# A change to a kernel

A Trainium2 kernel in Tile. Each change is traced through the code before it is run; then its result is given, and at the end why.

## The inputs

From the reference program:

~~~python
D_MODEL = 1024
BATCH = 1
SEQ = 512
DEPTH = 1
SSD_EXPAND = 2
D_INNER = SSD_EXPAND * D_MODEL
SSD_HEAD_DIM = 64
SSD_HEADS = D_INNER // SSD_HEAD_DIM
SSD_GROUPS = 8
D_STATE = 128
SSD_CONV = 4
SSD_CHUNK = 128
SSD_CONV_DIM = D_INNER + 2 * SSD_GROUPS * D_STATE
SSD_NORM_GROUP = D_INNER // SSD_GROUPS
ATTN_WINDOWS = (128, 512, 2048)
ATTN_DILATIONS = (1, 4, 16)
ATTN_N_GROUPS = 3
ATTN_HEADS_PER_GROUP = 8
ATTN_HEAD_DIM = 64
ATTN_BLOCK = 128
ATTN_WIDTH = ATTN_N_GROUPS * ATTN_HEADS_PER_GROUP * ATTN_HEAD_DIM
ATTN_OUT = ATTN_HEADS_PER_GROUP * ATTN_HEAD_DIM
D_FF = 2816
FFN_CONV = 3
EPS = 1e-6
IN_WIDTHS = (D_INNER, SSD_CONV_DIM, SSD_HEADS, ATTN_WIDTH, ATTN_WIDTH, ATTN_WIDTH, D_MODEL, D_MODEL)
IN_SPLITS = tuple(sum(IN_WIDTHS[:i + 1]) for i in range(len(IN_WIDTHS) - 1))
D_IN_PROJ = sum(IN_WIDTHS)
kernel_name = 'hybrid_ssd_dilated_attn_block'
_drawn_inputs = setup_inputs
def setup_inputs(seed: int = 0) -> dict:
    key = jax.random.key(seed)
    ks = jax.random.split(key, 20)
    f32 = jnp.float32
    def dense(k, shape, fan_in):
        return jax.random.normal(k, shape, f32) * fan_in ** -0.5
    def gain(k, shape):
        return 1.0 + 0.05 * jax.random.normal(k, shape, f32)
    x = jax.random.normal(ks[0], (BATCH, SEQ, D_MODEL), f32)
    norm1_g = gain(ks[1], (DEPTH, D_MODEL))
    w_in = dense(ks[2], (DEPTH, D_MODEL, D_IN_PROJ), D_MODEL)
    ssd_conv_w = dense(ks[3], (DEPTH, SSD_CONV, SSD_CONV_DIM), SSD_CONV)
    ssd_conv_b = 0.02 * jax.random.normal(ks[4], (DEPTH, SSD_CONV_DIM), f32)
    dt0 = jnp.exp(jax.random.uniform(ks[5], (DEPTH, SSD_HEADS), f32, math.log(1e-3), math.log(1e-1)))
    dt_bias = dt0 + jnp.log(-jnp.expm1(-dt0))
    a_log = jnp.log(jax.random.uniform(ks[6], (DEPTH, SSD_HEADS), f32, 1.0, 16.0))
    d_skip = 1.0 + 0.1 * jax.random.normal(ks[7], (DEPTH, SSD_HEADS), f32)
    ssd_norm_g = gain(ks[8], (DEPTH, D_INNER))
    w_ssd_proj = dense(ks[9], (DEPTH, D_INNER, D_MODEL), D_INNER)
    q_norm_g = gain(ks[10], (DEPTH, ATTN_HEAD_DIM))
    k_norm_g = gain(ks[11], (DEPTH, ATTN_HEAD_DIM))
    w_attn_proj = dense(ks[12], (DEPTH, ATTN_OUT, D_MODEL), ATTN_OUT)
    w_out = dense(ks[13], (DEPTH, D_MODEL, D_MODEL), D_MODEL)
    norm2_g = gain(ks[14], (DEPTH, D_MODEL))
    w_up = dense(ks[15], (DEPTH, D_MODEL, 2 * D_FF), D_MODEL)
    ffn_conv_w = dense(ks[16], (DEPTH, FFN_CONV, 2 * D_FF), FFN_CONV)
    ffn_conv_b = 0.02 * jax.random.normal(ks[17], (DEPTH, 2 * D_FF), f32)
    w_down = dense(ks[18], (DEPTH, D_FF, D_MODEL), D_FF)
    return {'x': x, 'norm1_g': norm1_g, 'w_in': w_in, 'ssd_conv_w': ssd_conv_w, 'ssd_conv_b': ssd_conv_b,
            'dt_bias': dt_bias, 'a_log': a_log, 'd_skip': d_skip, 'ssd_norm_g': ssd_norm_g,
            'w_ssd_proj': w_ssd_proj, 'q_norm_g': q_norm_g, 'k_norm_g': k_norm_g,
            'w_attn_proj': w_attn_proj, 'w_out': w_out, 'norm2_g': norm2_g, 'w_up': w_up,
            'ffn_conv_w': ffn_conv_w, 'ffn_conv_b': ffn_conv_b, 'w_down': w_down}
def setup_inputs(seed=0):
    import zlib
    import numpy as np
    out = dict(_drawn_inputs(seed))
    spreads = {}
    factors = {'ssd_conv_b': 3.782, 'q_norm_g': 8.0, 'k_norm_g': 8.0, 'ffn_conv_b': 4.343}
    for name, (base, spread) in spreads.items():
        noise = np.random.default_rng([zlib.crc32(name.encode()), seed]).standard_normal(out[name].shape)
        drawn = base * np.exp(spread * noise) if base else spread * noise
        out[name] = __import__('jax').numpy.asarray(drawn.astype(out[name].dtype))
    for name, factor in factors.items():
        out[name] = (out[name] * factor).astype(out[name].dtype)
    return out
~~~

## The kernel

This version passes the check below.

~~~python
from contextlib import ExitStack
import concourse.bass as bass
import concourse.tile as tile
from concourse import mybir
from concourse.masks import make_identity
from concourse._compat import with_exitstack
F32 = mybir.dt.float32
F32R = mybir.dt.float32r
AF = mybir.ActivationFunctionType
ALU = mybir.AluOpType
AX = mybir.AxisListType
PSUM = bass.MemoryType.PSUM
DRAM = bass.MemoryType.DRAM
P = 128
S = 512
NT = S // P
D = 1024
KD = D // P
EPS = 1e-6
NEG = -1.0e30
LAG, PVLAG, QLAG = 2, 2, 4
LW = (3, 0, 0)
COMB = 11
G0, G1, GN = (2, 1, 1, 1), (5, 2, 4, 2), (7, 2, 2)
G2W, YL = 4, 3
NL = (1, 3, 2, 1)
Z0, XS0, B0, C0, DT0 = 0, 2048, 4096, 5120, 6144
Q0, K0, V0, GS0, GA0 = 6176, 7712, 9248, 10784, 11808
DFF = 2816
NF = DFF // P
@with_exitstack
def kernel_body(
    ctx: ExitStack,
    tc: tile.TileContext,
    x, norm1_g, w_in, ssd_conv_w, ssd_conv_b, dt_bias, a_log, d_skip, ssd_norm_g,
    w_ssd_proj, q_norm_g, k_norm_g, w_attn_proj, w_out, norm2_g, w_up,
    ffn_conv_w, ffn_conv_b, w_down, out,
):
    nc = tc.nc
    x, out = x[0], out[0]
    w_in, w_ssd_proj, w_attn_proj, w_out, w_up, w_down = (
        w[0] for w in (w_in, w_ssd_proj, w_attn_proj, w_out, w_up, w_down))
    def stt(o, a, s, b, op0, op1):
        nc.vector.scalar_tensor_tensor(o, a, s, b, op0=op0, op1=op1)
    def pool(name, side="left", bufs=1):
        return tc.tile_pool(name=name, bufs=bufs, side=side, reuse_waits="tile")
    cp = ctx.enter_context(pool("const"))
    wp = ctx.enter_context(pool("weights"))
    pp = ctx.enter_context(tc.tile_pool(name="psum", bufs=1, space=PSUM))
    dp = ctx.enter_context(tc.tile_pool(name="dram", bufs=1, space=DRAM))
    def bank(tag, name):
        return pp.tile([P, 512], F32, tag=tag, name=name, bufs={"mm": 4, "tr": 2, "aux": 2}[tag])
    def chan_piece(w, c0, n, k0=0, nk=KD):
        return w[k0 * P:(k0 + nk) * P, c0:c0 + n].rearrange("(k p) c -> p k c", p=P)
    pieces = []
    for g in range(3):
        for c0 in ((V0, Q0, K0) if g < 2 else (Q0, K0, V0)):
            pieces += [chan_piece(w_in, c0 + g * 512, 512, k, 2) for k in range(0, KD, 2)]
    for g in range(8):
        pieces += [chan_piece(w_in, c, P) for c in (
            B0 + g * P, C0 + g * P, XS0 + g * 256, XS0 + g * 256 + P, Z0 + g * 256, Z0 + g * 256 + P)]
    pieces += [chan_piece(w_in, c0 + m * P, P) for c0 in (GS0, GA0) for m in range(KD)]
    pieces += [chan_piece(w_attn_proj, m * 256, 256, 0, 4) for m in range(4)]
    pieces += [chan_piece(w_ssd_proj, m * 512, 512, k, 2) for m in range(2) for k in range(0, 16, 2)]
    pieces += [chan_piece(w_out, n * 512, 512, k, 2) for n in range(2) for k in range(0, KD, 2)]
    pieces += [chan_piece(w_up, i * DFF + m * P, P) for m in range(NF) for i in range(2)]
    pieces += [chan_piece(w_down, n * 512, 512, k, 2) for n in range(2) for k in range(0, NF, 2)]
    raws, made = [], []
    used = [0]
    def load_piece():
        n = len(raws)
        raw = wp.tile([P, pieces[n].shape[1], pieces[n].shape[2]], F32, tag="raw", name=f"raw{n}", bufs=3)
        nc.sync.dma_start(raw, pieces[n])
        raws.append(raw)
    def make_piece():
        n = len(made)
        if n == len(pieces):
            return
        if n == len(raws):
            load_piece()
        raw, shape = raws[n], list(raws[n].shape)
        hi = wp.tile(shape, F32R, tag="whi", name=f"whi{n}", bufs=3)
        lo = wp.tile(shape, F32R, tag="wlo", name=f"wlo{n}", bufs=3)
        nc.scalar.copy(hi, raw)
        nc.vector.tensor_sub(lo, raw, hi.bitcast(F32))
        made.append((hi, lo))
    def prefetch(n=2):
        while len(made) < min(used[0] + n, len(pieces)):
            make_piece()
    def next_piece(ahead=1):
        i = used[0]
        used[0] += 1
        while len(made) < min(i + 1 + ahead, len(pieces)):
            make_piece()
        return made[i]
    sides = []
    def tick():
        for s in list(sides):
            if s[1] > 0:
                s[1] -= 1
                continue
            try:
                s[1] = (next(s[0]) or 1) - 1
            except StopIteration:
                sides.remove(s)
    def start(gen, wait=0):
        sides.append([gen, wait])
    def finish():
        while sides:
            tick()
    def mm_chan(ps, w, xh, xl, c=0, n=P, nk=KD, t0=0, nt=S, ticks=True, lo_first=False):
        hi, lo = w
        i, total = 0, 3 * nk
        for a, b in ((hi, xh), (lo, xh), (hi, xl)) if lo_first else ((hi, xh), (hi, xl), (lo, xh)):
            for k in range(nk):
                nc.tensor.matmul(ps[:, t0:t0 + nt], a[:, k, c:c + n], b[:, k, t0:t0 + nt],
                                 start=(i == 0), stop=(i == total - 1))
                i += 1
                if ticks and i == 12 and total > 12:
                    prefetch()
                    tick()
    ctx.enter_context(tc.manual_schedule(engines={mybir.EngineType.PE}))
    ident = cp.tile([P, P], F32, tag="ident", name="ident")
    make_identity(nc, ident)
    ones = cp.tile([P, P], F32, tag="ones", name="ones")
    nc.vector.memset(ones, 1.0)
    ones_r = cp.tile([P, 1], F32R, tag="ones_r", name="ones_r")
    nc.vector.tensor_copy(ones_r, ones[:, 0:1])
    nhalf = cp.tile([P, 1], F32, tag="nhalf", name="nhalf")
    nc.vector.memset(nhalf, -0.5)
    epsb = cp.tile([P, 1], F32, tag="epsb", name="epsb")
    nc.vector.memset(epsb, EPS)
    triu = cp.tile([P, P], F32, tag="triu", name="triu")
    nc.gpsimd.affine_select(out=triu, in_=ones, pattern=[[1, P]], compare_op=ALU.is_ge,
                            fill=0.0, base=0, channel_multiplier=-1)
    tril = cp.tile([P, P], F32, tag="tril", name="tril")
    nc.gpsimd.affine_select(out=tril, in_=ones, pattern=[[-1, P]], compare_op=ALU.is_ge,
                            fill=0.0, base=0, channel_multiplier=1)
    sc = cp.tile([P, 376], F32, tag="sc", name="sc")
    CW, CB, GS, FB, QG, DB, FW = 0, 128, 168, 192, 236, 238, 239
    qkg = sc[:, 372:374]
    dsk = cp.tile([P, 16], F32, tag="dsk", name="dsk")
    dtb = cp.tile([64, 1], F32, tag="dtb", name="dtb")
    nc.gpsimd.memset(dtb, 0.0)
    acs = cp.tile([P, NT, 32], F32, tag="acs", name="acs")
    dtt = cp.tile([P, NT, 32], F32, tag="dtt", name="dtt")
    dtd = cp.tile([P, NT, 32], F32, tag="dtd", name="dtd")
    cdec = cp.tile([P, NT, 32], F32, tag="cdec", name="cdec")
    wd2 = cp.tile([P, KD, 64], F32R, tag="wd2", name="wd2")
    scr_a = dp.tile([32, S], F32, tag="scr_a", name="scr_a")
    scr_e = dp.tile([32, S], F32, tag="scr_e", name="scr_e")
    stat = dp.tile([S, 3, 16], F32, tag="stat", name="stat")
    scr_v = dp.tile([8, S], F32, tag="scr_v", name="scr_v")
    scr_r = dp.tile([8, S], F32, tag="scr_r", name="scr_r")
    scr_f = dp.tile([24, S], F32, tag="scr_f", name="scr_f")
    comb_cm = pool("comb")
    comb = comb_cm.__enter__()
    hT_cm = pool("hT")
    hT = hT_cm.__enter__()
    hh = hT.tile([P, KD, S], F32R, tag="hh", name="hh")
    hl = hT.tile([P, KD, S], F32R, tag="hl", name="hl")
    ap_cm = pool("attn_out", side="right")
    ap = ap_cm.__enter__()
    ah = ap.tile([P, 4, S], F32R, tag="ah", name="ah")
    al = ap.tile([P, 4, S], F32R, tag="al", name="al")
    yp_cm = pool("ssd_y", side="right")
    yp = yp_cm.__enter__()
    ysb = yp.tile([P, 16, S], F32, tag="ysb", name="ysb")
    def wide(b):
        return ysb[:, b:b + 2, :].rearrange("p a b -> p (a b)")
    def rstd(ss, rs, n):
        nc.vector.tensor_scalar(ss, ss, 1.0 / n, EPS, op0=ALU.mult, op1=ALU.add)
        return nc.gpsimd.tensor_tensor(rs, ss, nhalf.broadcast_to(tuple(ss.shape)) if ss.shape[1] > 1 else nhalf, op=ALU.pow)
    def transpose_half(hn, t, half, name, oh, ol):
        ps = bank("tr", f"tr_{name}{t}_{half}")
        for k in range(4):
            kk = half * 4 + k
            nc.tensor.transpose(ps[:, k * P:(k + 1) * P], hn[:, kk * P:(kk + 1) * P], ident)
        p3 = ps.rearrange("p (k t) -> p k t", k=4)
        o = (slice(None), slice(half * 4, half * 4 + 4), slice(t * P, (t + 1) * P))
        nc.scalar.copy(oh[o], p3)
        return lambda: nc.vector.tensor_sub(ol[o], p3, oh[o].bitcast(F32))
    gbr = ysb[0:1, 14:16, :].rearrange("p a b -> p (a b)")
    nc.sync.dma_start(gbr, norm1_g)
    for t in range(NT):
        nc.sync.dma_start(wide(2 * t), x[t * P:(t + 1) * P, :])
        if t < 2:
            load_piece()
    def warm(n, name):
        ps = bank("tr", f"ps_warm{name}")
        for i in range(n):
            nc.tensor.matmul(ps[:, :P], ones, ones, start=True, stop=True)
    gb1 = []
    def gain(i):
        ps = bank("aux", f"ps_gb{i}")
        nc.tensor.matmul(ps, ones[0:1, :], gbr[:, i * 512:(i + 1) * 512], start=True, stop=True)
        gb1.append(ps)
    warm(4, "a")
    gain(0)
    gain(1)
    rs1, rest, marks = {}, {}, {}
    def first_norm(t):
        xt = wide(2 * t)
        ss = cp.tile([P, 1], F32, tag="ss", name=f"ss_{t}", bufs=4)
        rs1[t] = cp.tile([P, 1], F32, tag="rs", name=f"rs_{t}", bufs=4)
        nc.scalar.activation(wide(12), xt, AF.Square, accum_out=ss)
        marks["pow"] = rstd(ss, rs1[t], D)
    def first_scale(t, half):
        c = slice(half * 512, (half + 1) * 512)
        xt = wide(2 * t)[:, c]
        stt(xt, xt, rs1[t], gb1[half], ALU.mult, ALU.mult)
    def first_t(t, half):
        rest[t, half] = transpose_half(wide(2 * t), t, half, "x", hh, hl)
    def first_l(t, half):
        rest[t, half]()
    def params():
        r1, r2, r3, r4 = (ysb[:n, 12, i * P:(i + 1) * P] for i, n in enumerate((128, 111, 88, 44)))
        dskr = ysb[:, 13, 0:32]
        nc.sync.dma_start(r1, ssd_conv_w[0].rearrange("k (b p) -> (k b) p", p=P))
        o = 0
        for v, n in ((ssd_conv_b, 32), (norm1_g, 8), (ssd_norm_g, 16), (norm2_g, 8), (ffn_conv_b, 44)):
            nc.sync.dma_start(r2[o:o + n, :], v[0].rearrange("(b p) -> b p", p=P))
            o += n
        for j, v in enumerate((q_norm_g, k_norm_g)):
            for i in range(2):
                nc.sync.dma_start(r2[o + j:o + j + 1, i * 64:(i + 1) * 64], v)
        nc.sync.dma_start(r2[o + 2:o + 3, 0:32], dt_bias)
        nc.sync.dma_start(r3, ffn_conv_w[0, 0:2].rearrange("k (b p) -> (k b) p", p=P))
        nc.sync.dma_start(r4, ffn_conv_w[0, 2].rearrange("(b p) -> b p", p=P))
        nc.sync.dma_start(dskr, d_skip[0].partition_broadcast(P))
        yield 3
        ps = bank("tr", "ps_sc")
        o = 0
        for r, n in ((r1, 128), (r2, 111), (r3, 88), (r4, 44)):
            nc.tensor.transpose(ps[:, o:o + n], r, ident[:n, :n])
            o += n
        nc.vector.tensor_copy(sc[:, :371], ps[:, :371])
        with tc.issue_after(marks["pow"].ins):
            nc.gpsimd.tensor_scalar(qkg[:, 0:1], sc[:, QG:QG + 1], 0.125, None, op0=ALU.mult)
            nc.gpsimd.tensor_copy(qkg[:, 1:2], sc[:, QG + 1:QG + 2])
            nc.gpsimd.tensor_copy(dtb[0:32], sc[0:32, DB:DB + 1])
            for i in range(2):
                c = slice(i * 64, (i + 1) * 64)
                nc.gpsimd.tensor_copy(dsk[c, :], dskr[c].rearrange("p (b i) -> p i b", i=2)[:, i, :])
    def time_steps():
        def small(i):
            return ysb[:, 13, i * P:(i + 1) * P] if i < 4 else ysb[:, 15, (i - 4) * P:(i - 3) * P]
        wdt = ysb[:, 14, 0:256].rearrange("p (k c) -> p k c", k=KD)
        nc.sync.dma_start(wdt, chan_piece(w_in, DT0, 32))
        abc = cp.tile([P, 32], F32, tag="abc", name="abc")
        nc.sync.dma_start(abc, a_log[0].partition_broadcast(P))
        yield 8
        with tc.issue_after(marks["pow"].ins):
            nc.gpsimd.tensor_copy(wd2[:, :, 0:32], wdt)
            nc.gpsimd.tensor_sub(wd2[:, :, 32:64], wdt, wd2[:, :, 0:32].bitcast(F32))
        with tc.issue_after(marks["v"].ins):
            nc.scalar.activation(abc, abc, AF.Exp)
        yield 1
        ps = bank("aux", "ps_dt")
        for i, h in enumerate((hh, hl)):
            for k in range(KD):
                nc.tensor.matmul(ps[:64, :], wd2[:, k, :], h[:, k, :],
                                 start=(i == 0 and k == 0), stop=(i == 1 and k == KD - 1))
        dtr = ysb[0:64, 12, :]
        nc.scalar.activation(dtr, ps[:64, :], AF.Identity, bias=dtb, scale=1.0)
        yield 1
        ps = bank("aux", "ps_dtT")
        for c in range(NT):
            nc.tensor.transpose(ps[:, c * 64:(c + 1) * 64], dtr[:, c * P:(c + 1) * P], ident[:64, :64])
        v, e, r, s_, s2, h = (small(i) for i in range(6))
        dt4 = ps[:, :256].rearrange("p (c i h) -> p i c h", c=NT, i=2)
        v3 = v.rearrange("p (c h) -> p c h", c=NT)
        nc.vector.tensor_copy(v3, dt4[:, 1])
        nc.vector.tensor_add(v3, v3, dt4[:, 0])
        stt(e, v, -1.0, v, ALU.mult, ALU.max)
        nc.scalar.activation(e, e, AF.Exp, scale=-1.0)
        yield 1
        nc.vector.tensor_scalar(r, e, 2.0, None, op0=ALU.add)
        nc.vector.reciprocal(r, r)
        nc.vector.tensor_mul(s_, e, r)
        nc.vector.tensor_mul(s2, s_, s_)
        nc.vector.tensor_scalar(h, s2, 1.0 / 17, None, op0=ALU.mult)
        yield 1
        for d in (15, 13, 11, 9, 7, 5, 3):
            stt(h, h, 1.0 / d, s2, ALU.add, ALU.mult)
        stt(h, h, 1.0, s_, ALU.add, ALU.mult)
        yield 1
        nc.vector.tensor_scalar(v, v, 0.0, None, op0=ALU.max)
        dt2 = dtt.rearrange("p c h -> p (c h)")
        stt(dt2, h, 2.0, v, ALU.mult, ALU.add)
        av = small(6)
        stt(av.rearrange("p (c h) -> p c h", c=NT), dtt, -1.0, abc.unsqueeze(1).broadcast_to((P, NT, 32)),
            ALU.mult, ALU.mult)
        yield 1
        ps = bank("aux", "ps_acs")
        nc.tensor.matmul(ps[:, 0:P], triu, av, start=True, stop=True)
        nc.tensor.matmul(ps[:, P:2 * P], ones, av, start=True, stop=True)
        acs2 = acs.rearrange("p c h -> p (c h)")
        nc.vector.tensor_copy(acs2, ps[:, 0:P])
        nc.scalar.activation(cdec.rearrange("p c h -> p (c h)"), ps[:, P:2 * P], AF.Exp)
        dd, ea = small(1), small(2)
        nc.vector.tensor_sub(dd, ps[:, P:2 * P], acs2)
        nc.vector.tensor_scalar(dd, dd, 0.0, None, op0=ALU.min)
        nc.scalar.activation(dd, dd, AF.Exp)
        nc.vector.tensor_mul(dtd.rearrange("p c h -> p (c h)"), dt2, dd)
        nc.scalar.activation(ea, acs2, AF.Exp)
        yield 2
        ps = bank("aux", "ps_acsT")
        nc.tensor.transpose(ps[:, 0:P], acs2, ident)
        nc.tensor.transpose(ps[:, P:2 * P], ea, ident)
        at = ysb[:, 14, 256:512].rearrange("p (j l) -> p j l", j=2)
        nc.vector.tensor_copy(at, ps[:, :2 * P].rearrange("p (j l) -> p j l", j=2))
        for j, scr in enumerate((scr_a, scr_e)):
            for c in range(NT):
                nc.sync.dma_start(scr[:, c * P:(c + 1) * P], at[c * 32:(c + 1) * 32, j, :])
    start(params(), 1)
    start(time_steps(), 6)
    aa_cm = pool("attn_a", side="right")
    aa = aa_cm.__enter__()
    ab_cm = pool("attn_b", side="right")
    ab = ab_cm.__enter__()
    mneg = aa.tile([P, 3, P], F32, tag="mneg", name="mneg")
    def masks():
        for j, src in enumerate((triu, tril)):
            nc.vector.tensor_scalar(mneg[:, j, :], src, -NEG, NEG, op0=ALU.mult, op1=ALU.add)
        res4 = aa.tile([P, 4], F32, tag="res4", name="res4")
        nc.vector.reduce_sum(res4, ident.rearrange("p (a b) -> p b a", b=4), axis=AX.X)
        nc.vector.tensor_mul(mneg[:, 2, :].rearrange("p (a b) -> p a b", b=4),
                             tril.rearrange("p (a b) -> p a b", b=4),
                             res4.unsqueeze(1).broadcast_to((P, 32, 4)))
        nc.vector.tensor_scalar(mneg[:, 2, :], mneg[:, 2, :], -NEG, NEG, op0=ALU.mult, op1=ALU.add)
        yield 1
    start(masks(), 3)
    kz = aa.tile([P, 4, 2, S], F32, tag="kz", name="kz")
    nc.gpsimd.memset(kz[64:128, :, 0, :], 0.0)
    nc.gpsimd.memset(kz[0:64, :, 1, :], 0.0)
    vts = [(aa, ab)[i].tile([P, NT, 512], F32, tag=f"vt{i}", name=f"vt{i}") for i in range(2)]
    qts = [(aa, ab)[i].tile([P, 4, S], F32, tag=f"qt{i}", name=f"qt{i}") for i in range(2)]
    sts = [comb.tile([P, NT, 2, 8], F32, tag=f"st{g}", name=f"st{g}") for g in range(3)]
    def tok(g, k, b, h):
        if g == 0:
            return h[:, k, b * P:(b + 1) * P]
        return h[:, k, :].rearrange("p (i q) -> p q i", q=4)[:, b, :]
    def proj_tok(g, name, fin, first=False):
        pss = [bank("mm", f"ps_{name}{b}") for b in range(NT)]
        def part(b, kq, w):
            for j, (w, xx) in enumerate(((w[0], hh), (w[0], hl), (w[1], hh))):
                for k in range(2):
                    nc.tensor.matmul(pss[b], tok(g, kq * 2 + k, b, xx), w[:, k, :],
                                     start=(kq == 0 and j == 0 and k == 0),
                                     stop=(kq == 3 and j == 2 and k == 1))
        if first:
            used[0] = 2
            with tc.manual_schedule(engines={mybir.EngineType.DVE, mybir.EngineType.Activation}):
                first_norm(0)
                warm(3, "b")
                first_scale(0, 0)
                make_piece()
                first_norm(1)
                first_t(0, 0)
                warm(2, "c")
                first_scale(0, 1)
                first_l(0, 0)
                part(0, 0, made[0])
                first_scale(1, 0)
                make_piece()
                first_norm(2)
                first_t(1, 0)
                first_scale(2, 0)
                first_norm(3)
                part(0, 1, made[1])
                first_l(1, 0)
                first_t(2, 0)
                first_scale(3, 0)
                part(1, 0, made[0])
                part(1, 1, made[1])
                first_t(0, 1)
                first_l(2, 0)
                first_t(3, 0)
                first_scale(1, 1)
                part(2, 0, made[0])
                part(2, 1, made[1])
                first_l(3, 0)
                first_l(0, 1)
                first_t(1, 1)
                first_scale(2, 1)
                make_piece()
                part(3, 0, made[0])
                first_scale(3, 1)
                first_l(1, 1)
                part(3, 1, made[1])
                first_t(2, 1)
                part(0, 2, made[2])
                first_t(3, 1)
                first_l(2, 1)
                part(1, 2, made[2])
                first_l(3, 1)
                make_piece()
                part(2, 2, made[2])
                part(3, 2, made[2])
                used[0] = 3
        for kq in range(3 if first else 0, 4):
            w = next_piece()
            for b in range(NT):
                part(b, kq, w)
                if kq == 3:
                    fin(b, pss[b])
                if b == 1:
                    prefetch()
                if b % 2:
                    tick()
    def norm_heads(which, g, b, ps):
        nm = f"{which}_{g}_{b}"
        qr = ab.tile([P, 512], F32, tag="qr", name=f"qr{nm}", bufs=4)
        nc.scalar.copy(qr, ps)
        sq = ab.tile([P, 512], F32, tag="qsq", name=f"qsq{nm}", bufs=1)
        nc.scalar.activation(sq, qr, AF.Square)
        ss = ab.tile([P, 8], F32, tag="qss", name=f"qss{nm}", bufs=4)
        nc.vector.reduce_sum(ss, sq.rearrange("p (h d) -> p h d", h=8), axis=AX.X)
        rs = ab.tile([P, 8], F32, tag="qrs", name=f"qrs{nm}", bufs=4)
        rstd(ss, rs, 64)
        def later():
            q3 = qr.rearrange("p (h d) -> p h d", h=8)
            nc.vector.tensor_mul(q3, q3, rs.unsqueeze(2).broadcast_to((P, 8, 64)))
            yield 1
            ps = bank("tr", f"ps_tq{nm}")
            for j in range(4):
                nc.tensor.transpose(ps[:, j * P:(j + 1) * P], qr[:, j * P:(j + 1) * P], ident)
            p3 = ps.rearrange("p (j t) -> p j t", j=4)
            bs = slice(b * P, (b + 1) * P)
            if which == 0:
                nc.scalar.activation(qts[g % 2][:, :, bs], p3, AF.Copy, scale=qkg[:, 0:1])
            else:
                nc.scalar.activation(kz[0:64, :, 0, bs], p3[0:64], AF.Copy, scale=qkg[0:64, 1:2])
                nc.vector.tensor_scalar(kz[64:128, :, 1, bs], p3[64:128], qkg[64:128, 1:2], None, op0=ALU.mult)
        start(later(), QLAG)
    pv = {}
    def chain(g, j, b, nb):
        nm = f"{g}_{j}_{b}"
        qt, vt, st = qts[g % 2], vts[g % 2], sts[g]
        nk = 2 if (g == 0 and b > 0) else 1
        n = nk * P
        k0 = (b - nk + 1) * P
        w = nb * 2 * n
        ps = bank("aux", f"ps_s{nm}")
        for i in range(nb):
            nc.tensor.matmul(ps[:, i * 2 * n:(i + 1) * 2 * n], qt[:, j, (b + i) * P:(b + i + 1) * P],
                             kz[:, j, :, k0 + i * P:k0 + i * P + n], start=True, stop=True)
        s = aa.tile([P, 512], F32, tag="s", name=f"s{nm}", bufs=3)
        s3 = s[:, :w].rearrange("p (r k) -> p r k", k=n)
        mk = mneg[:, 2] if g == 2 else mneg[:, 2 - nk:2].rearrange("p a k -> p (a k)")
        nc.vector.tensor_add(s3, ps[:, :w].rearrange("p (r k) -> p r k", k=n),
                             mk.unsqueeze(1).broadcast_to((P, 2 * nb, n)))
        nc.vector.reduce_max(st[:, b:b + nb, 0, 2 * j:2 * j + 2], s3.rearrange("p (b h) k -> p b h k", h=2),
                             axis=AX.X, negate=True)
        for i in range(nb):
            for h in range(2):
                nc.scalar.activation(s3[:, 2 * i + h], s3[:, 2 * i + h], AF.Exp, bias=st[:, b + i, 0, 2 * j + h:2 * j + h + 1],
                                     accum_out=st[:, b + i, 1, 2 * j + h:2 * j + h + 1])
        yield LAG
        pst = bank("tr", f"ps_pt{nm}")
        for o in range(0, w, P):
            nc.tensor.transpose(pst[:, o:o + P], s[:, o:o + P], ident)
        pt = aa.tile([P, 512], F32, tag="pt", name=f"pt{nm}", bufs=3)
        nc.scalar.copy(pt[:, :w], pst[:, :w])
        yield PVLAG
        if b == 0:
            pv[g, j] = bank("aux", f"ps_pv{g}_{j}")
        pso = pv[g, j]
        for i in range(nb):
            for h in range(2):
                for kb in range(nk):
                    o = ((i * 2 + h) * nk + kb) * P
                    nc.tensor.matmul(pso[h * 64:(h + 1) * 64, (b + i) * P:(b + i + 1) * P],
                                     vt[:, b + i - nk + 1 + kb, (2 * j + h) * 64:(2 * j + h + 1) * 64],
                                     pt[:, o:o + P], start=(kb == 0), stop=(kb == nk - 1))
        if b + nb == NT:
            o = ysb[:, 4 + 4 * g + j, :]
            if g == 0:
                nc.vector.tensor_copy(o, pso)
            else:
                nc.vector.tensor_copy(o.rearrange("p (i q) -> p q i", q=4), pso.rearrange("p (q i) -> p q i", q=4))
            if j == 3:
                for c in range(NT):
                    dst = (stat[c * P:(c + 1) * P, g, :] if g == 0 else
                           stat.rearrange("(i q) g s -> q i g s", q=4)[c, :, g, :])
                    nc.sync.dma_start(dst, st[:, c].rearrange("p a h -> p (a h)"))
                if g == 2:
                    start(combine(), COMB)
    def launch(g):
        nb = 1 if g == 0 else 2
        for j in range(4):
            for b in range(0, NT, nb):
                start(chain(g, j, b, nb))
                yield 1
    def combine():
        st = comb.tile([P, NT, 3, 2, 8], F32, tag="cst", name="cst")
        nc.sync.dma_start(st, stat.rearrange("(t p) g (a h) -> p t g a h", p=P, a=2))
        yield 1
        mx = comb.tile([P, NT, 8], F32, tag="mx", name="mx")
        nc.vector.tensor_tensor(mx, st[:, :, 0, 0, :], st[:, :, 1, 0, :], op=ALU.min)
        nc.vector.tensor_tensor(mx, mx, st[:, :, 2, 0, :], op=ALU.min)
        f = comb.tile([P, NT, 3, 8], F32, tag="f", name="f")
        for g in range(3):
            nc.vector.tensor_sub(f[:, :, g, :], mx, st[:, :, g, 0, :])
        nc.scalar.activation(f, f, AF.Exp)
        den = comb.tile([P, NT, 8], F32, tag="den", name="den")
        tmp = comb.tile([P, NT, 3, 8], F32, tag="tmp", name="tmp")
        for g in range(3):
            nc.vector.tensor_mul(tmp[:, :, g, :], f[:, :, g, :], st[:, :, g, 1, :])
        nc.vector.tensor_add(den, tmp[:, :, 0, :], tmp[:, :, 1, :])
        nc.vector.tensor_add(den, den, tmp[:, :, 2, :])
        nc.vector.reciprocal(den, den)
        for g in range(3):
            nc.vector.tensor_mul(f[:, :, g, :], f[:, :, g, :], den)
        yield 2
        ps = bank("tr", "ps_fT")
        for t in range(NT):
            nc.tensor.transpose(ps[:24, t * P:(t + 1) * P], f[:, t].rearrange("p g h -> p (g h)"), ident)
        ft = comb.tile([24, S], F32, tag="ft", name="ft")
        nc.vector.tensor_copy(ft, ps[:24, :])
        nc.sync.dma_start(scr_f, ft)
        yield 2
        fbs = {}
        def load(j, g):
            fbs[j, g] = comb.tile([P, S], F32, tag="fb", name=f"fb{j}_{g}", bufs=3)
            for i in range(2):
                r = g * 8 + 2 * j + i
                nc.sync.dma_start(fbs[j, g][i * 64:(i + 1) * 64, :], scr_f[r, :].partition_broadcast(64))
        for g in range(3):
            load(0, g)
        yield 2
        for j in range(4):
            acc = ysb[:, 4 + j, :]
            for g in range(3):
                num = ysb[:, 4 + 4 * g + j, :]
                nc.vector.tensor_mul(num, num, fbs[j, g])
                if g > 0:
                    nc.vector.tensor_add(acc, acc, num)
                if j < 3:
                    load(j + 1, g)
            nc.scalar.copy(ah[:, j, :], acc)
            yield 1
            nc.vector.tensor_sub(al[:, j, :], acc, ah[:, j, :].bitcast(F32))
            yield 1
    for g in range(3):
        def keep_v(b, ps):
            marks["v"] = nc.scalar.copy(vts[g % 2][:, b, :], ps)
        def proj_v():
            proj_tok(g, f"v{g}_", keep_v, g == 0)
        if g < 2:
            proj_v()
        for which in (0, 1):
            proj_tok(g, f"qk{which}{g}_", lambda b, ps: norm_heads(which, g, b, ps))
        start(launch(g), QLAG + LW[g])
        if g == 2:
            proj_v()
    sa_cm = pool("ssd_a")
    late = {}
    def conv4(ps, blk, acc):
        nc.scalar.activation(acc, ps, AF.Identity, bias=sc[:, CB + blk:CB + blk + 1],
                             scale=sc[:, CW + 96 + blk:CW + 97 + blk])
        for sh in (1, 2, 3):
            i = CW + (3 - sh) * 32 + blk
            stt(acc[:, sh:], ps[:, :S - sh], sc[:, i:i + 1], acc[:, sh:], ALU.mult, ALU.add)
    decay = {}
    def load_decay(g):
        if g < 8:
            hs = slice(4 * g, 4 * g + 4)
            bc = late["b"].tile([P, 4, S], F32, tag="bc", name=f"bc_{g}", bufs=2)
            nc.sync.dma_start(bc, scr_a[hs, :].partition_broadcast(P))
            eb = late["b"].tile([P, 2, S], F32, tag="eb", name=f"eb_{g}", bufs=2)
            for i in range(2):
                nc.sync.dma_start(eb[i * 64:(i + 1) * 64],
                                  scr_e[hs, :].rearrange("(b i) l -> i b l", i=2)[i].partition_broadcast(64))
            decay[g] = bc, eb
    def ssd_side(g, bct, xst, zs, at):
        sp = late["b"]
        def T(tag, shape, bufs=1):
            return sp.tile(shape, F32, tag=tag, name=f"{tag}_{g}", bufs=bufs)
        hs = slice(4 * g, 4 * g + 4)
        mt, eb = decay[g]
        m4 = mt.rearrange("p h (c l) -> p h c l", c=NT)
        nc.vector.tensor_sub(m4, acs[:, :, hs].rearrange("p c h -> p h c").unsqueeze(3).broadcast_to((P, 4, NT, P)), m4)
        yield 1
        nc.scalar.activation(mt, mt, AF.Relu)
        nc.scalar.activation(mt, mt, AF.Exp, scale=-1.0)
        yield at["cb"]
        cbm = T("cbm", [P, NT, P])
        ps = bank("aux", f"ps_cb{g}")
        for c in range(NT):
            cs = slice(c * P, (c + 1) * P)
            nc.tensor.matmul(ps[:, cs], bct[:, 0, cs], bct[:, 1, cs], start=True, stop=True)
        nc.vector.tensor_mul(cbm, ps.rearrange("p (c l) -> p c l", c=NT),
                             triu.unsqueeze(1).broadcast_to((P, NT, P)))
        btok = T("btok", [P, 3, P])
        ps = bank("tr", f"ps_bt{g}")
        for c in range(3):
            nc.tensor.transpose(ps[:, c * P:(c + 1) * P], bct[:, 0, c * P:(c + 1) * P], ident)
        nc.scalar.copy(btok.rearrange("p c n -> p (c n)"), ps[:, :3 * P])
        yield 1
        nc.vector.tensor_mul(m4, m4, cbm.unsqueeze(1).broadcast_to((P, 4, NT, P)))
        yield at["x"]
        xdt = T("xdt", [P, NT, 4, 64])
        xdc = T("xdc", [P, 3, 4, 64])
        for hf in range(2):
            ps = bank("tr", f"ps_xt{g}_{hf}")
            for c in range(2):
                for j in range(2):
                    o = c * 256 + j * P
                    t0 = (2 * hf + c) * P
                    nc.tensor.transpose(ps[:, o:o + P], xst[:, j, t0:t0 + P], ident)
            p4 = ps.rearrange("p (c h d) -> p c h d", c=2, h=4)
            cc = slice(2 * hf, 2 * hf + 2)
            nc.vector.tensor_mul(xdt[:, cc], p4, dtt[:, cc, hs].unsqueeze(3).broadcast_to((P, 2, 4, 64)))
            n = 2 - hf
            cc = slice(2 * hf, 2 * hf + n)
            nc.vector.tensor_mul(xdc[:, cc], p4[:, :n], dtd[:, cc, hs].unsqueeze(3).broadcast_to((P, n, 4, 64)))
            yield 1
        prev = T("prev", [P, 3, 4, 64])
        pst = [bank("aux", f"ps_st{g}_{i}") for i in range(2)]
        sts = [pst[c // 2][:, c % 2 * 256:c % 2 * 256 + 256] for c in range(3)]
        for c in range(3):
            nc.tensor.matmul(sts[c], btok[:, c, :], xdc[:, c].rearrange("p h d -> p (h d)"),
                             start=True, stop=True)
        for c in range(3):
            p3 = sts[c].rearrange("p (h d) -> p h d", h=4)
            if c == 0:
                nc.vector.tensor_copy(prev[:, 0], p3)
            else:
                nc.vector.tensor_mul(prev[:, c], prev[:, c - 1],
                                     cdec[:, c, hs].unsqueeze(2).broadcast_to((P, 4, 64)))
                nc.vector.tensor_add(prev[:, c], prev[:, c], p3)
        yield at["y"]
        sq = T("sq", [P, 2, S])
        for j in range(2):
            b = 2 * g + j
            y = ysb[:, b, :]
            psy = bank("aux", f"ps_y{g}_{j}")
            for c in range(NT):
                cs = slice(c * P, (c + 1) * P)
                for i in range(2):
                    nc.tensor.matmul(psy[i * 64:(i + 1) * 64, cs], xdt[:, c, 2 * j + i, :],
                                     mt[:, 2 * j + i, cs], start=True, stop=True)
            pso = bank("aux", f"ps_o{g}_{j}")
            for c in range(1, NT):
                cs = slice(c * P, (c + 1) * P)
                nc.tensor.matmul(pso[:, cs], prev[:, c - 1, 2 * j:2 * j + 2, :].rearrange("p h d -> p (h d)"),
                                 bct[:, 1, cs], start=True, stop=True)
            stt(y, xst[:, j, :], dsk[:, b:b + 1], psy, ALU.mult, ALU.add)
            nc.vector.tensor_mul(sq[:, j, P:], pso[:, P:], eb[:, j, P:])
            nc.vector.tensor_add(y[:, P:], y[:, P:], sq[:, j, P:])
            nc.vector.tensor_mul(y, y, zs[:, j, :])
            nc.scalar.activation(sq[:, j, :], y, AF.Square)
            yield YL - j
        load_decay(g + 2)
        nc.gpsimd.tensor_add(sq[:, 0, :], sq[:, 0, :], sq[:, 1, :])
        yield NL[0]
        sr = sp.tile([P, 2, S], F32R, tag="sr", name=f"sr_{g}", bufs=1)
        nc.scalar.copy(sr[:, 0, :], sq[:, 0, :])
        nc.gpsimd.tensor_sub(sr[:, 1, :], sq[:, 0, :], sr[:, 0, :].bitcast(F32))
        yield NL[1]
        ps = bank("aux", f"ps_n{g}")
        nc.tensor.matmul(ps[0:1, :], ones_r, sr[:, 0, :], start=True, stop=False)
        nc.tensor.matmul(ps[0:1, :], ones_r, sr[:, 1, :], start=False, stop=True)
        vv = T("vv", [1, S])
        nc.scalar.activation(vv, ps[0:1, :], AF.Identity, bias=epsb[0:1], scale=1.0 / 256)
        nc.sync.dma_start(scr_v[g], vv)
        yield NL[2]
        rv = T("rv", [P, NT], 2)
        nc.sync.dma_start(rv, scr_v[g].rearrange("(p c) -> p c", c=NT))
        yield NL[3]
        nc.gpsimd.tensor_tensor(rv, rv, nhalf.broadcast_to((P, NT)), op=ALU.pow)
        nc.sync.dma_start(scr_r[g].rearrange("(p c) -> p c", c=NT), rv)
    def silus(*tiles):
        for o in tiles:
            nc.scalar.activation(o, o, AF.Silu)
        yield 1
    normal = dict(zip(("cb", "x", "y"), GN))
    tiles = {}
    def branch_tiles(g):
        tiles[g] = [late["a"].tile([P, 2, S], F32, tag=t, name=f"{t}_{g}", bufs=2) for t in ("bct", "xst", "zs")]
        return tiles[g]
    for g in range(8):
        if g > 1:
            branch_tiles(g)
        if g > 1:
            start(ssd_side(g, *tiles[g], normal), G2W if g == 2 else 0)
        banks = []
        for i in range(6):
            w = next_piece()
            banks.append(bank("mm", f"ps_ssd{g}_{i}"))
            mm_chan(banks[i], w, hh, hl)
            if (g, i) == (0, 1):
                ab_cm.__exit__(None, None, None)
                late["a"] = sa_cm.__enter__()
                branch_tiles(0)
            if (g, i) != (0, 0):
                bct, xst, zs = tiles[g]
                for k in ((0, 1) if (g, i) == (0, 1) else (i,)):
                    if k < 2:
                        conv4(banks[k], 16 + 8 * k + g, bct[:, k, :])
                    elif k < 4:
                        conv4(banks[k], 2 * g + k - 2, xst[:, k - 2, :])
                    else:
                        nc.scalar.copy(zs[:, k - 4, :], banks[k])
            if i % 2 and g > 0:
                start(silus(tiles[g][i // 2]), 1)
            tick()
            if (g, i) == (0, 4):
                assert not any(s[0].__name__ in ("chain", "launch") for s in sides)
                aa_cm.__exit__(None, None, None)
                sb_cm = pool("ssd_b", side="right")
                late["b"] = sb_cm.__enter__()
                load_decay(0)
                load_decay(1)
                start(ssd_side(0, *tiles[0], dict(zip(("cb", "x", "y"), G0))), G0[3])
            if (g, i) == (0, 5):
                start(ssd_side(1, *branch_tiles(1), dict(zip(("cb", "x", "y"), G1))), G1[3])
                start(silus(*tiles[0]), 1)
    def gate(m, o):
        w = next_piece()
        ps = bank("mm", f"ps_gate{m}")
        mm_chan(ps, w, hh, hl)
        nc.scalar.activation(o, ps, AF.Sigmoid)
        tick()
    early = [late["a"].tile([P, 2, S], F32, tag=t, name=f"{t}_gate", bufs=2) for t in ("bct", "xst", "zs")]
    for m in range(6):
        gate(m, early[m // 2][:, m % 2, :])
    finish()
    sb_cm.__exit__(None, None, None)
    gp_cm = pool("gates", side="right")
    gp = gp_cm.__enter__()
    gt = gp.tile([P, 16, S], F32, tag="gt", name="gt")
    for i in range(3):
        nc.gpsimd.tensor_copy(gt[:, 2 * i:2 * i + 2, :], early[i])
    sa_cm.__exit__(None, None, None)
    for m in range(6, 16):
        if m < 14:
            g = m - 6
            rr = gp.tile([P, S], F32, tag="rr", name=f"rr{g}", bufs=2)
            nc.sync.dma_start(rr, scr_r[g].partition_broadcast(P))
            for b in (2 * g, 2 * g + 1):
                stt(ysb[:, b, :], ysb[:, b, :], sc[:, GS + b:GS + b + 1], rr, ALU.mult, ALU.mult)
        gate(m, gt[:, m, :])
    for m2 in range(4):
        w = next_piece()
        for j in range(2):
            m = 2 * m2 + j
            ps = bank("mm", f"ps_ap{m}")
            mm_chan(ps, w, ah, al, c=j * P, nk=4)
            nc.vector.tensor_mul(gt[:, 8 + m, :], gt[:, 8 + m, :], ps)
    hT_cm.__exit__(None, None, None)
    comb_cm.__exit__(None, None, None)
    mp_cm = pool("merged")
    mp = mp_cm.__enter__()
    mh = mp.tile([P, KD, S], F32R, tag="mh", name="mh")
    ml = mp.tile([P, KD, S], F32R, tag="ml", name="ml")
    with pool("ysplit") as sp:
        splits = {}
        def split_y(n):
            if n not in splits and n < 16:
                splits[n] = []
                for k in range(2):
                    b = (n % 8) * 2 + k
                    yh = sp.tile([P, S], F32R, tag="yh", name=f"yh{n}_{k}", bufs=6)
                    yl = sp.tile([P, S], F32R, tag="yl", name=f"yl{n}_{k}", bufs=6)
                    nc.scalar.copy(yh, ysb[:, b, :])
                    nc.vector.tensor_sub(yl, ysb[:, b, :], yh.bitcast(F32))
                    splits[n].append((yh, yl))
            return splits.get(n)
        for m4 in range(2):
            pss = [bank("mm", f"ps_sp{m4}_{j}") for j in range(4)]
            for k2 in range(8):
                hi, lo = next_piece()
                ys = split_y(8 * m4 + k2)
                split_y(8 * m4 + k2 + 1)
                for j in range(4):
                    if j == 2:
                        prefetch()
                    cs = slice(j * P, (j + 1) * P)
                    for i, (w, xi) in enumerate(((hi, 0), (hi, 1), (lo, 0))):
                        for k in range(2):
                            nc.tensor.matmul(pss[j], w[:, k, cs], ys[k][xi],
                                             start=(k2 == 0 and i == 0 and k == 0),
                                             stop=(k2 == 7 and i == 2 and k == 1))
            for j in range(4):
                m = m4 * 4 + j
                nc.vector.tensor_mul(gt[:, m, :], gt[:, m, :], pss[j])
                nc.vector.tensor_add(gt[:, m, :], gt[:, m, :], gt[:, 8 + m, :])
                nc.scalar.copy(mh[:, m, :], gt[:, m, :])
                nc.vector.tensor_sub(ml[:, m, :], gt[:, m, :], mh[:, m, :].bitcast(F32))
    gp_cm.__exit__(None, None, None)
    yp_cm.__exit__(None, None, None)
    ap_cm.__exit__(None, None, None)
    x1_cm = pool("x1", side="right")
    x1p = x1_cm.__enter__()
    x1 = x1p.tile([P, NT, D], F32, tag="x1", name="x1")
    h2h = x1p.tile([P, KD, S], F32R, tag="h2h", name="h2h")
    h2l = x1p.tile([P, KD, S], F32R, tag="h2l", name="h2l")
    nc.sync.dma_start(x1, x.rearrange("(t p) d -> p t d", p=P))
    def mm_tok(xh, xl, nk, name, fin, last):
        pss = [bank("mm", f"ps_{name}{b}") for b in range(NT)]
        def part(b, k0, w):
            for j, (ww, xx) in enumerate(((w[0], xh), (w[0], xl), (w[1], xh))):
                for k in range(2):
                    nc.tensor.matmul(pss[b], xx[:, k0 + k, b * P:(b + 1) * P], ww[:, k, :],
                                     start=(k0 == 0 and j == 0 and k == 0),
                                     stop=(k0 == nk - 2 and j == 2 and k == 1))
        for k0 in range(0, nk - 2 * last, 2):
            w = next_piece()
            for b in range(NT):
                part(b, k0, w)
                if b == 1:
                    prefetch()
        ws = [next_piece(0) for i in range(last)]
        def ending(b):
            for i, w in enumerate(ws):
                part(b, nk - 2 * last + 2 * i, w)
            return pss[b]
        if fin is None:
            return ending
        prefetch(1)
        for b in range(NT):
            fin(b, ending(b))
    np_cm = pool("norm2", side="right")
    n2 = np_cm.__enter__()
    gb2 = n2.tile([P, D], F32, tag="gb2", name="gb2")
    nc.sync.dma_start(gb2, norm2_g[0].partition_broadcast(P))
    sums = n2.tile([P, NT, 2], F32, tag="sums", name="sums")
    def add_x1(nh, b, ps):
        cs = slice(nh * 512, (nh + 1) * 512)
        nc.vector.tensor_add(x1[:, b, cs], x1[:, b, cs], ps)
        junk = n2.tile([P, 512], F32, tag="junk", name=f"junk{nh}_{b}", bufs=2)
        nc.scalar.activation(junk, x1[:, b, cs], AF.Square, accum_out=sums[:, b, nh:nh + 1])
    rs2, hn2, rest2 = {}, {}, {}
    def second_norm(b):
        ss = n2.tile([P, 1], F32, tag="ss2", name=f"ss2_{b}", bufs=4)
        rs2[b] = n2.tile([P, 1], F32, tag="rs2", name=f"rs2_{b}", bufs=4)
        nc.vector.tensor_add(ss, sums[:, b, 0:1], sums[:, b, 1:2])
        rstd(ss, rs2[b], D)
        hn2[b] = n2.tile([P, D], F32, tag="hn", name=f"hn{b}", bufs=2)
    def second_scale(b, half):
        c = slice(half * 512, (half + 1) * 512)
        stt(hn2[b][:, c], x1[:, b, c], rs2[b], gb2[:, c], ALU.mult, ALU.mult)
    def second_t(b):
        for half in range(2):
            rest2[b, half] = transpose_half(hn2[b], b, half, "h", h2h, h2l)
    mm_tok(mh, ml, KD, "wo0_", lambda b, ps: add_x1(0, b, ps), 1)
    ending = mm_tok(mh, ml, KD, "wo1_", None, 2)
    with tc.manual_schedule(engines={mybir.EngineType.DVE, mybir.EngineType.Activation}):
        prefetch(1)
        add_x1(1, 0, ending(0))
        second_norm(0)
        second_scale(0, 0)
        add_x1(1, 1, ending(1))
        second_scale(0, 1)
        second_norm(1)
        second_scale(1, 0)
        ps = ending(2)
        second_t(0)
        add_x1(1, 2, ps)
        second_scale(1, 1)
        second_norm(2)
        rest2[0, 0]()
        rest2[0, 1]()
        second_scale(2, 0)
        ps = ending(3)
        second_t(1)
        add_x1(1, 3, ps)
        second_scale(2, 1)
        rest2[1, 0]()
        rest2[1, 1]()
        second_norm(3)
        up0 = [bank("mm", f"ps_u0_{i}") for i in range(2)]
        wu = [next_piece()]
        mm_chan(up0[0], wu[0], h2h, h2l, nt=256, ticks=False, lo_first=True)
        second_scale(3, 0)
        second_scale(3, 1)
        second_t(2)
        wu.append(next_piece(0))
        rest2[2, 0]()
        rest2[2, 1]()
        mm_chan(up0[1], wu[1], h2h, h2l, nt=256, ticks=False)
        prefetch(1)
        second_t(3)
        rest2[3, 0]()
        rest2[3, 1]()
        for i in range(2):
            mm_chan(up0[i], wu[i], h2h, h2l, t0=256, nt=256, ticks=False, lo_first=True)
    ff_cm = pool("ffn")
    act_cm = pool("act")
    def conv3(ps, blk, name):
        acc = late["f"].tile([P, S], F32, tag="facc", name=f"facc{name}", bufs=3)
        nc.scalar.activation(acc, ps, AF.Identity, bias=sc[:, FB + blk:FB + blk + 1],
                             scale=sc[:, FW + 88 + blk:FW + 89 + blk])
        for sh in (1, 2):
            i = FW + (2 - sh) * 44 + blk
            stt(acc[:, sh:], ps[:, :S - sh], sc[:, i:i + 1], acc[:, sh:], ALU.mult, ALU.add)
        return acc
    for m in range(NF):
        blocks = up0 if m == 0 else [bank("mm", f"ps_u{m}_{i}") for i in range(2)]
        if m == 0:
            np_cm.__exit__(None, None, None)
            mp_cm.__exit__(None, None, None)
            late["f"] = ff_cm.__enter__()
            late["act"] = act_cm.__enter__()
            act_h = late["act"].tile([P, NF, S], F32R, tag="acth", name="acth")
            act_l = late["act"].tile([P, NF, S], F32R, tag="actl", name="actl")
        for i in range(2):
            if m > 0:
                mm_chan(blocks[i], next_piece(), h2h, h2l)
            acc = conv3(blocks[i], m + NF * i, f"{m}_{i}")
            if i == 0:
                nc.scalar.activation(acc, acc, AF.Silu)
                gate_acc = acc
            else:
                nc.vector.tensor_mul(acc, acc, gate_acc)
                nc.scalar.copy(act_h[:, m, :], acc)
                nc.vector.tensor_sub(act_l[:, m, :], acc, act_h[:, m, :].bitcast(F32))
    def store(nh):
        def fin(b, ps):
            cs = slice(nh * 512, (nh + 1) * 512)
            nc.vector.tensor_add(x1[:, b, cs], x1[:, b, cs], ps)
            nc.sync.dma_start(out[b * P:(b + 1) * P, cs], x1[:, b, cs])
        return fin
    for nh in range(2):
        mm_tok(act_h, act_l, NF, f"wd{nh}_", store(nh), 2)
    act_cm.__exit__(None, None, None)
    ff_cm.__exit__(None, None, None)
    x1_cm.__exit__(None, None, None)
_INS = ['x', 'norm1_g', 'w_in', 'ssd_conv_w', 'ssd_conv_b', 'dt_bias', 'a_log', 'd_skip', 'ssd_norm_g',
        'w_ssd_proj', 'q_norm_g', 'k_norm_g', 'w_attn_proj', 'w_out', 'norm2_g', 'w_up',
        'ffn_conv_w', 'ffn_conv_b', 'w_down']
_OUTS = [((1, 512, 1024), 'float32')]
def kernel(**inputs):
    import numpy as _np
    import concourse.bacc as _bacc
    import concourse.tile as _tile
    from concourse import mybir as _mybir
    from concourse.bass_utils import run_bass_kernel_spmd as _run
    nc = _bacc.Bacc("TRN2", target_bir_lowering=False, num_devices=1)
    arrays, args = {}, []
    for name in _INS:
        a = _np.ascontiguousarray(inputs[name])
        arrays[f"in_{name}_dram"] = a
        args.append(nc.dram_tensor(f"in_{name}_dram", a.shape, _mybir.dt.from_np(a.dtype), kind="ExternalInput").ap())
    for i, (shape, dtype) in enumerate(_OUTS):
        dt = _mybir.dt.from_np(_np.dtype(dtype))
        args.append(nc.dram_tensor(f"out_{i}_dram", shape, dt, kind="ExternalOutput").ap())
    with _tile.TileContext(nc) as tc:
        kernel_body(tc, *args)
    r = _run(nc, [arrays], core_ids=[0])
    return r.results[0]["out_0_dram"]
~~~

## The check

Each version is built for the chip and then run in the instruction-level simulator with its race detector on. The run must end, and the outputs must be finite and agree with the reference within bounds. A version can fail by a data race, a semaphore race, a deadlock, NaN or inf, wrong values, a read of memory that it has not written, or a refusal by the build. The simulator fills memory that was never written with NaN and refuses most reads of bytes that still belong to an earlier tile. Tile gives a tile its slot at its first write; tiles of one tag take their slots in the order in which the code first writes them, while other ready work may be reordered; a deadlock over slots is found when the kernel is built. The race detector takes semaphore waits and drains, with what follows from them, as order. Queue order serves between TensorE's matmuls and transposes, except in the row-tile case below; on another engine it does not order a compute instruction's write after an earlier compute instruction's read, whatever the distance. It also counts as data races, when nothing orders them, two engines on one PSUM bank and 32-partition quadrant, reads included; two matmuls from different row tiles of one tiling mode into one bank and quadrant; and two Pool instructions in which different Q7 cores both read or both write the same 16 partitions, the cores being counted from each operand's start partition. A wait on an engine's compute instruction covers its earlier compute instructions. Most reads of SBUF or PSUM bytes last written under another tensor's name are refused, padding included.

## Change 1, to the kernel above

~~~diff
--- before.py
+++ after.py
@@ -63,6 +63,7 @@
     pieces += [chan_piece(w_attn_proj, m * 256, 256, 0, 4) for m in range(4)]
     pieces += [chan_piece(w_ssd_proj, m * 512, 512, k, 2) for m in range(2) for k in range(0, 16, 2)]
     pieces += [chan_piece(w_out, n * 512, 512, k, 2) for n in range(2) for k in range(0, KD, 2)]
+    first_up = len(pieces)
     pieces += [chan_piece(w_up, i * DFF + m * P, P) for m in range(NF) for i in range(2)]
     pieces += [chan_piece(w_down, n * 512, 512, k, 2) for n in range(2) for k in range(0, NF, 2)]
     raws, made = [], []
@@ -76,6 +77,18 @@
         n = len(made)
         if n == len(pieces):
             return
+        if n >= first_up:
+            src = pieces[n]
+            def part(i):
+                tag = ("whi", "wlo", "raw")[(2 * (n - first_up) + i) % 3]
+                t = wp.tile(list(src.shape), F32 if tag == "raw" else F32R, tag=tag, name=f"{tag}{n}", bufs=3)
+                return t.bitcast(F32R) if tag == "raw" else t
+            hi, lo = part(0), part(1)
+            nc.gpsimd.dma_start(hi, src)
+            nc.scalar.mul(lo, hi.bitcast(F32), -1.0)
+            nc.gpsimd.dma_start(lo, src, accum_op=ALU.add)
+            made.append((hi, lo))
+            return
         if n == len(raws):
             load_piece()
         raw, shape = raws[n], list(raws[n].shape)
@@ -85,6 +98,8 @@
         nc.vector.tensor_sub(lo, raw, hi.bitcast(F32))
         made.append((hi, lo))
     def prefetch(n=2):
+        if first_up + 4 <= used[0] < len(pieces) - 4:
+            n += 1
         while len(made) < min(used[0] + n, len(pieces)):
             make_piece()
     def next_piece(ahead=1):
~~~

### Trace

1. The hunks.
 - Hunk 1: `first_up = len(pieces)` marks the first `w_up` index.
 - Hunk 2: in `make_piece`, pieces from `first_up` on take two tiles from tags `whi`, `wlo`, `raw` in rotation (3 slots each). `hi` comes by a Pool-queue DMA, `lo` by `nc.scalar.mul`, then an accumulating Pool DMA. `raws` is no longer appended to.
 - Hunk 3: `prefetch` goes one piece deeper for `first_up + 4 <= used[0] < len(pieces) - 4`.

2. Shapes and space. `w_up` pieces are `[128, 8, 128]` and `w_down` pieces `[128, 2, 512]`: 1024 elements, 4096 bytes per partition. Earlier pieces are also 1024 elements (8x128, 2x512, 4x256). Each tag keeps its 3 slots of 4096 bytes, so there is no growth.

3. Counts. `w_up` gives 22 * 2 = 44 pieces and `w_down` 2 * 11 = 22, so u0..u43 and d0..d21 (= u44..u65). The early `return` skips `load_piece`. Does a later reader use `raws[n]` for n >= `first_up`? Only the old path reads it, and that path is not reached again. `load_piece` outside `make_piece` runs only twice at the start.

4. Rotation by hand: u0 takes (whi, wlo), u1 (raw, whi), u2 (wlo, raw), u3 (whi, wlo), u4 (raw, whi). Name the last three old pieces o-3, o-2, o-1.
 - whi: u0 takes o-3's slot, u1's lo o-2's, u3 o-1's, u4's lo u0's.
 - wlo: u0 takes o-3's, u2's hi o-2's, u3 o-1's, u5 u0's.
 - raw: u1 takes o-3's, u2 o-2's, u4 o-1's. Those need only the old ACT copy and DVE subtract.
 In steady state half h = 2k + i replaces half h - 9, so piece k needs u(k-5)'s lo and u(k-4)'s hi released.

5. Slot deadlock at the handover? In `mm_tok(... "wo1_", None, 2)` the loop consumes o-4 and o-3, and `ws` holds o-2 and o-1 until `ending(3)`. The manual block's `prefetch(1)` makes u0, needing only o-3, whose matmuls are earlier on PE. `wu = [next_piece()]` makes u1: its lo needs o-2, last read in `ending(3)`. That call is `ps = ending(3)`, earlier on PE and independent of u1. The second `prefetch(1)`, with `used[0]` = first_up + 2, makes u2, needing o-2. No cycle.

6. ACT and DVE are in manual order there. u0's `nc.scalar.mul` precedes `add_x1(1, 0)`'s Square and waits for u0's hi DMA, which waits for o-3 only. u1's mul follows `rest2[1, 1]()` and waits for `ending(3)`, whose matmuls need mh, ml and ws. u2's mul precedes `second_t(3)`'s ACT copies and needs o-2. Every wait points backwards.

7. Can the Pool queue close a cycle, since `rstd` puts its pow there? u0's accumulating DMA waits for u0's mul, and that mul waits for no pow. u1's accumulating DMA waits for `ending(3)` and u1's mul; pow of block 3 waits for `add_x1(1, 3)`, after `ending(3)`. In either Pool order, u1's mul follows ACT work that needs pows 0 to 2 at most, besides `add_x1(1, 3)`'s Square. Pow 3 before u1 waits for nothing of u1: `mm_chan` on `wu[0]` reads u0, and u1's lo is first read by `up0[1]`, after `second_t(2)`. u1's accumulation before pow 3 also ends, since ACT's entries up to u1's mul do not need pow 3. This closes.

8. Deeper prefetch, first trip: m=1, i=1 uses u3 with `used[0]` = first_up + 4. n becomes 3, so pieces through u6 are made, and u6 needs u2, whose matmuls precede. In general `used` = v makes piece v+2, needing v-2, while v-1 is in use. Middle trip: v=24 makes u26, needing u22. The hazard would be needing v-1 itself; `% 3` over nine halves stops one piece short of it.

9. Held `ws` in `w_down`, nh=0: the loop uses d0..d8. At d8, `used` is 9 and d11 is made, needing d7. `ws` = d9, d10. The following `prefetch(1)` becomes 2, since 11 < 18, and makes d12 ahead of `ending`. It needs d7's lo and d8's hi (half 24 - 9 = 15, 25 - 9 = 16), and neither is in `ws`. Then nh=1: at d11, `used`=12 makes d13 and d14; d14 needs d10, finished in the previous `ending(3)` on PE.

10. The end: at `used`=17 the bound makes d19, needing d15. From 18 on, n is 2. Last `prefetch` in the loop: `used`=20 has d20 and d21 made. `min(..., len(pieces))` bounds the index.

11. Data order within a piece. hi DMA, then mul reads hi, then the accumulate reads and writes lo, then matmuls read. The Trainium skill's DMA page warns that nothing holds an accumulate's bytes against another access, and that the earlier DMA's semaphore must be awaited. Here the other writer of lo is the ACT mul, and Tile's tracked WAW gives its wait. The slot's previous occupant was read after its own writes landed, and the new first write waits for that release. The mul completely initialises lo, so the accumulate reads no unwritten bytes.

12. Aliasing by name: a `raw` tile is F32 with `t.bitcast(F32R)`, same tensor and same bytes. `hi.bitcast(F32)` on that view returns to F32. Matmul slices `a[:, k, c:c + n]` work on the 3-D view. The name `f"{tag}{n}"` is unique because old names stop below `first_up` and the two tags of a piece differ.

13. Legality. The Trainium skill's DMA page puts both cast and accumulate on GpSimd, and says a float32r destination always casts; both DMAs are on `nc.gpsimd`. Destinations are SBUF, with each element named once. Runs are 512 bytes for `w_up` (1024 runs, 64 per engine if spread over 16) and 2 KiB for `w_down`: modest rings. Does a cast combined with an accumulate pass? The Trainium skill does not say they exclude each other, nor that they combine. This stays open.

14. Values. If hi = round(w), mul gives exactly -hi, since negation keeps representability. Adding fp32 w gives w - hi, rounded to F32R, as the old subtract did. A different rounding of hi would be compensated by lo, which is computed from the stored hi. The remaining suspicion: if the accumulate rounds the source to F32R before adding, lo becomes 0 and the FFN weights lose their low part. The printed code does not decide this; a sum formed before the store rounds is the more natural reading.

15. Other readers: `mm_chan` takes `hi, lo = w`, and `mm_tok` uses w[0] and w[1]. The pair keeps its order even when its tags are (wlo, raw). No consumer depends on the tag.

16. Weighing. Slot rotation, deeper prefetch and Pool ordering all close. The riskiest new access is `nc.gpsimd.dma_start(lo, src, accum_op=ALU.add)`; its order closes with `nc.scalar.mul(lo, hi.bitcast(F32), -1.0)` as the tracked earlier write. What remains is a possible refusal of cast with accumulate, or a lost low part. The forecast is a pass.

Verdict before the run: it passes the check (chance of passing: 70 in 100).

### Result

The version passed the check. It also gave the right result on a Trainium2 chip.

## Why change 1 passed

A near version deadlocked:

~~~text
DeadlockException: Deadlock detected!
Tile wlo130_6868 (needed by I-6870, InstDMACopy from kernel.py::87) is waiting for a slot of tag 'wlo' of pool 'weights' (bufs=3); all of that tag's slots are held by wlo126_6627, wlo127_6657, wlo128_6675.
Tile whi129_6680 (needed by I-6682, InstActivation from kernel.py::88) is waiting for a slot of tag 'whi' of pool 'weights' (bufs=3); all of that tag's slots are held by whi126_6626, whi127_6656, whi128_6674.
If the tiles on a line above must be live at the same time, raise bufs= for their tag or give some of them another tag.
  line 966, in kernel: with _tile.TileContext(nc) as tc:
~~~

From that version to this one:

~~~diff
--- before.py
+++ after.py
@@ -99,5 +99,5 @@
         made.append((hi, lo))
     def prefetch(n=2):
-        if used[0] >= first_up:
+        if first_up + 4 <= used[0] < len(pieces) - 4:
             n += 1
         while len(made) < min(used[0] + n, len(pieces)):
~~~

The easiest place to break is the handover. Counting `pieces` gives `first_up` = 128. In `mm_tok(... "wo1_", None, 2)`, `ws` holds 126 and 127 until `ending(3)`, while ACT and DVE are in written order. Piece 129 takes (raw, whi), and its whi half needs 126's slot.

In this version `first_up + 4 <= used[0]` is false at `used[0]` = 128, so the first `prefetch(1)` makes only 128. Piece 129 waits for `wu = [next_piece()]`, after `ps = ending(3)`.

The near version's `used[0] >= first_up` made 129 at once. Its `nc.scalar.mul` then stood on ACT before `add_x1(1, 0)`'s Square. That mul waits for `ending(3)`; on PE `ending(3)` stands behind `second_t(0)`, whose scaling needs the Square. The message shows this: `whi129_6680`, needed by `InstActivation`, with the slots held by 126, 127 and 128. `wlo130_6868` is the `hi` tile of the next piece, 130, whose DMA waits for 126's wlo slot, so it is likely a consequence.

The rule comes from the code and the message: in a manually ordered stream, a slot wait must not precede work that its release needs. From `used[0]` = 132 the deeper prefetch reaches piece v+2, which needs v-2, already consumed. The accumulate is ordered after the mul that writes `lo`.

The trace in hindsight. The cause was reached. Steps 5 and 6 decided it: the first `prefetch(1)` makes only u0, and u1's mul follows `ending(3)`. Steps 4, 8 and 9 recount correctly: piece k needs the lo of k-5 and the hi of k-4.

None of the steps fails. Steps 13 and 14 left open whether a casting DMA may accumulate, and whether the source is rounded first; step 14 leaned on a guess. The build, the simulator and the chip run settle that it is accepted and gives the right result. Step 16 named the accumulate as the riskiest access, though the near version broke at the slot handover that step 5 had closed.

To carry over. When a prefetch depth or a tag rotation changes, find for each newly made tile the slot it replaces and that slot's last reader. Then check that in every manually ordered engine stream the waiting instruction stands after all work that reader needs.
